# A change to a kernel

A Trainium2 kernel in Tile. Each change is traced through the code before it is run; then its result is given, and at the end why.

## The inputs

From the reference program:

~~~python
D_MODEL = 1024
BATCH = 1
SEQ = 512
DEPTH = 2
HEAD_DIM = 64
D_RNN = D_MODEL // 2
H_RNN = D_RNN // HEAD_DIM
RNN_BLOCK = D_RNN // H_RNN
CONV_W = 4
RG_C = 8.0
H_FOX = (D_MODEL // 2) // HEAD_DIM
FOX_W = H_FOX * HEAD_DIM
H_SB = D_MODEL // HEAD_DIM
SB_W = H_SB * HEAD_DIM
D_FF = 11 * D_MODEL // 4
Q_BLOCK = 128
RMS_EPS = 1e-6
N_EVEN = (DEPTH + 1) // 2
N_ODD = DEPTH // 2
HY_IN = 2 * D_RNN + 3 * FOX_W + H_FOX
HY_MIX = D_RNN + FOX_W
kernel_name = "hybrid_rglru_fox_stickbreak_macaron"
_drawn_inputs = setup_inputs
def setup_inputs(seed: int = 0) -> dict:
    key = jax.random.key(seed)
    ks = jax.random.split(key, 20)
    f32 = jnp.float32
    def nrm(k, shape, fan_in):
        return jax.random.normal(k, shape, f32) * (fan_in ** -0.5)
    a0 = jax.random.uniform(ks[9], (N_EVEN, D_RNN), f32, 0.9, 0.999)
    return {
        "x": jax.random.normal(ks[0], (BATCH, SEQ, D_MODEL), f32),
        "ffn_norm": 1.0 + 0.05 * jax.random.normal(ks[1], (DEPTH, 2, D_MODEL), f32),
        "ffn_w_in": nrm(ks[2], (DEPTH, 2, D_MODEL, 2 * D_FF), D_MODEL),
        "ffn_w_out": nrm(ks[3], (DEPTH, 2, D_FF, D_MODEL), D_FF),
        "mix_norm": 1.0 + 0.05 * jax.random.normal(ks[4], (DEPTH, D_MODEL), f32),
        "hy_w_in": nrm(ks[5], (N_EVEN, D_MODEL, HY_IN), D_MODEL),
        "rg_conv_w": nrm(ks[6], (N_EVEN, CONV_W, D_RNN), CONV_W),
        "rg_conv_b": 0.02 * jax.random.normal(ks[7], (N_EVEN, D_RNN), f32),
        "rg_gate_w": nrm(ks[8], (N_EVEN, 2, H_RNN, RNN_BLOCK, RNN_BLOCK), RNN_BLOCK),
        "rg_gate_b": 0.02 * jax.random.normal(ks[10], (N_EVEN, 2, D_RNN), f32),
        "rg_lambda": jnp.log(a0) - jnp.log1p(-a0),
        "fox_fgate_b": jax.random.uniform(ks[11], (N_EVEN, H_FOX), f32, 1.0, 4.0),
        "fox_qk_norm": 1.0 + 0.05 * jax.random.normal(ks[12], (N_EVEN, 2, HEAD_DIM), f32),
        "hy_w_out": nrm(ks[13], (N_EVEN, HY_MIX, D_MODEL), HY_MIX),
        "sb_w_qkv": nrm(ks[14], (N_ODD, D_MODEL, 3 * SB_W), D_MODEL),
        "sb_w_out": nrm(ks[15], (N_ODD, SB_W, D_MODEL), SB_W),
    }
def setup_inputs(seed=0):
    import zlib
    import numpy as np
    out = dict(_drawn_inputs(seed))
    spreads = {}
    factors = {'rg_conv_b': 2.729, 'rg_gate_b': 28.57, 'fox_qk_norm': 4.743}
    for name, (base, spread) in spreads.items():
        noise = np.random.default_rng([zlib.crc32(name.encode()), seed]).standard_normal(out[name].shape)
        drawn = base * np.exp(spread * noise) if base else spread * noise
        out[name] = __import__('jax').numpy.asarray(drawn.astype(out[name].dtype))
    for name, factor in factors.items():
        out[name] = (out[name] * factor).astype(out[name].dtype)
    return out
~~~

## The kernel

This version passes the check below. Lines that stand in the diff are not repeated here, as marked.

~~~python
from contextlib import ExitStack
import numpy as np
import concourse.bass as bass
import concourse.tile as tile
from concourse import mybir
from concourse._compat import with_exitstack
from concourse.masks import make_identity
F32 = mybir.dt.float32
F32R = mybir.dt.float32r
AF = mybir.ActivationFunctionType
ALU = mybir.AluOpType
AX = mybir.AxisListType
P = 128
S = 512
D = 1024
KT = D // P
DFF = 2816
NF = DFF // P
NB = S // P
HD = 64
H_FOX = 8
H_SB = 16
EPS = 1e-6
NEG = -1.0e30
PSUM = bass.MemoryType.PSUM
G0 = 0
CW0 = 48
CB0 = 64
GB0 = 68
LA0 = 76
QK0 = 80
FB0 = 82
NPAR = 83
@with_exitstack
def kernel_body(ctx: ExitStack, tc: tile.TileContext, x, par, ffn_in, ffn_out,
                      hy_ug, hy_qkv, hy_f, rg_w, hy_out, sb_qk, sb_v, sb_out, out):
    nc = tc.nc
    V, A, G, T, SY = nc.vector, nc.scalar, nc.gpsimd, nc.tensor, nc.sync
    const = ctx.enter_context(tc.tile_pool(name="const", bufs=1))
    state = ctx.enter_context(tc.tile_pool(name="state", bufs=1))
    wp = ctx.enter_context(tc.tile_pool(name="wp", bufs=1))
    ps = ctx.enter_context(tc.tile_pool(name="ps", bufs=1, space=PSUM))
    def psum(tag, bufs):
        return ps.tile([P, S], F32, tag=tag, bufs=bufs, name=tag)
    def pmm():
        return psum("mm", 4)
    par_sb = const.tile([P, NPAR], F32, name="par_sb")
    SY.dma_start(out=par_sb, in_=par)
    def pcol(c):
        return par_sb[:, c:c + 1]
    ident = const.tile([P, P], F32, name="ident")
    make_identity(nc, ident)
    identr = const.tile([P, P], F32R, name="identr")
    V.tensor_copy(out=identr, in_=ident)
    mhalf = const.tile([P, 16], F32, name="mhalf")
    V.memset(mhalf, -0.5)
    ones = const.tile([P, 1], F32, name="ones")
    V.memset(ones, 1.0)
    zero = const.tile([P, 1], F32, name="zero")
    V.memset(zero, 0.0)
    mask_c = const.tile([P, P], F32R, name="mask_c")
    mask_s = const.tile([P, P], F32R, name="mask_s")
# ... lines 63 to 88 stand in the diff
        A.activation(out=xh[k], in_=xT[k], func=AF.Identity, scale=gc)
        V.scalar_tensor_tensor(out=xl[k], in0=xT[k], scalar=gc, in1=xh[k].bitcast(F32),
                               op0=ALU.mult, op1=ALU.subtract)
        if k == 0:
# ... lines 93 to 99 stand in the diff
            T.matmul(out=pt[:, tb:tb + 1], lhsT=acc[0][:, tb * P:(tb + 1) * P], rhs=ones,
                     start=True, stop=True)
        rt = state.tile([P, NB], F32, tag="rt", bufs=2, name="rt")
        V.tensor_scalar(out=rt, in0=pt[:, :NB], scalar1=1.0 / D, scalar2=EPS, op0=ALU.mult, op1=ALU.add)
        G.tensor_tensor(out=rt, in0=rt, in1=mhalf[:, :NB], op=ALU.pow)
        pb = psum("t", 2)
        for tb in range(NB):
            T.transpose(out=pb[:, tb * P:(tb + 1) * P], in_=rt[:, tb:tb + 1].broadcast_to([P, P]),
                        identity=ident)
        rb = state.tile([P, S], F32, tag="rb", bufs=1, name="rb")
        A.copy(out=rb, in_=pb)
        return rt, rb
    def xp(k, sl=slice(None)):
# ... lines 113 to 126 stand in the diff
                a = gp.tile([P, S], F32, tag="a", bufs=2, name="a")
                b = gp.tile([P, S], F32, tag="b", bufs=2, name="b")
                V.tensor_tensor(out=a, in0=pa, in1=rb, op=ALU.mult)
                A.activation(out=a, in_=a, func=AF.Silu)
                V.tensor_tensor(out=b, in0=pb, in1=rb, op=ALU.mult)
                V.tensor_tensor(out=b, in0=b, in1=a, op=ALU.mult)
                h = gp.tile([P, S], F32R, name=f"gh{j}")
                l = gp.tile([P, S], F32R, name=f"gl{j}")
                A.copy(out=h, in_=b)
# ... lines 136 to 141 stand in the diff
                for c in range(0, NF, KT):
                    n = min(KT, NF - c)
                    w = split(ffn_out[f, d, :, c * P:(c + n) * P], n * P, "wo")
                    pairs += [(cols(w, k), (gh[c + k], gl[c + k])) for k in range(n)]
                mm3(po, pairs)
                V.scalar_tensor_tensor(out=xT[d], in0=po, scalar=0.5, in1=xT[d], op0=ALU.mult, op1=ALU.add)
                if last:
# ... lines 149 to 158 stand in the diff
        V.tensor_tensor(out=ww, in0=sm, in1=sm, op=ALU.mult)
        V.tensor_scalar(out=pp, in0=ww, scalar1=1.0 / 17.0, scalar2=None, op0=ALU.mult)
        for q in range(15, 2, -2):
            V.scalar_tensor_tensor(out=pp, in0=pp, scalar=1.0 / q, in1=ww, op0=ALU.add, op1=ALU.mult)
        V.scalar_tensor_tensor(out=sm, in0=pp, scalar=1.0, in1=sm, op0=ALU.add, op1=ALU.mult)
        V.tensor_scalar(out=sm, in0=sm, scalar1=2.0, scalar2=None, op0=ALU.mult)
    def hybrid(g_next):
# ... lines 166 to 199 stand in the diff
                proj(split(hy_ug[i], D, "wu"), pu)
                if i == 0:
                    rt, rb = rstd()
# ... lines 203 to 213 stand in the diff
                ch = wk("ch", F32R)[:, :S]
# ... lines 215 to 306 stand in the diff
                for pr in range(2):
                    h = mp.tile([P, S], F32R, tag=f"{dst[0]}h", bufs=3, name="qkh")
                    l = mp.tile([P, S], F32R, tag=f"{dst[0]}l", bufs=3, name="qkl")
                    g = gq[:, which:which + 1]
                    A.activation(out=h, in_=ptr[pr], func=AF.Identity, scale=g)
                    V.scalar_tensor_tensor(out=l, in0=ptr[pr], scalar=g, in1=h.bitcast(F32),
                                           op0=ALU.mult, op1=ALU.subtract)
                    dst[1][2 * half + pr] = (h, l)
            def v_unit(half):
                w = [split(hy_qkv[2, half, c], D, "wv") for c in range(2)]
                for tb in range(NB):
# ... lines 318 to 325 stand in the diff
                yp = y_tile()
                y.append(yp)
# ... lines 328 to 355 stand in the diff
            def out_proj(c, fin):
                for dq in range(4):
                    w = split(hy_out[c, dq], D, "who")
                    for dd in range(2):
                        d = 2 * dq + dd
                        po = pmm()
                        mm3(po, [(cols(w, k, dd * P, P, 256), y[4 * c + k]) for k in range(4)])
# ... lines 363 to 391 stand in the diff
                pt = psum("t", 2)
                for kb in range(b + 1):
                    T.transpose(out=pt[:, kb * P:(kb + 1) * P], in_=w[:, kb * P:(kb + 1) * P], identity=ident)
                cs = slice((b % 2) * P, (b % 2 + 1) * P)
                ptv = pt.rearrange("p (k q) -> p k q", q=P)[:, :b + 1]
                A.copy(out=th[:, :b + 1, cs], in_=ptv)
                V.tensor_tensor(out=tl[:, :b + 1, cs], in0=ptv, in1=th[:, :b + 1, cs].bitcast(F32),
                                op=ALU.subtract)
            q0 = half * 256
            n_mm = 3 * nk
            i = 0
            for kb in range(nk):
                vh, vl = v_of(kb)
                o = P if kb == nk - 1 else 0
                for l, r in ((vh, th), (vh, tl), (vl, th)):
                    T.matmul(out=po[:, q0 + o:q0 + 256], lhsT=l, rhs=r[:, kb, o:], start=(i == 0),
                             stop=(i == n_mm - 1), skip_group_check=True)
                    i += 1
        A.copy(out=yp[0][hs], in_=po[hs])
        V.tensor_tensor(out=yp[1][hs], in0=po[hs], in1=yp[0][hs].bitcast(F32), op=ALU.subtract)
    def stick(g_next):
        with ExitStack() as es:
            mp = es.enter_context(tc.tile_pool(name="sb", bufs=1))
            def wk(name, dt=F32):
# ... lines 416 to 421 stand in the diff
                nonlocal rt, rb
                for j in range(2):
                    pt = pmm()
# ... lines 425 to 434 stand in the diff
            def v_unit(q):
                w = [split(sb_v[q, c], D, "wv") for c in range(2)]
                for tb in range(NB):
                    pt = pmm()
                    mm3(pt[:, :256], [(xp(k, slice(tb * P, (tb + 1) * P)), cols(w[k // 4], k % 4, 0, 256, 256))
                                      for k in range(KT)])
                    h = mp.tile([P, 256], F32R, tag=f"vh{tb}", bufs=2, name="vh")
                    l = mp.tile([P, 256], F32R, tag=f"vl{tb}", bufs=2, name="vl")
                    A.activation(out=h, in_=pt[:, :256], func=AF.Identity, scale=rt[:, tb:tb + 1])
                    V.scalar_tensor_tensor(out=l, in0=pt[:, :256], scalar=rt[:, tb:tb + 1], in1=h.bitcast(F32),
                                           op0=ALU.mult, op1=ALU.subtract)
                    vv[q, tb] = (h, l)
            def sb_pair(p):
                yp = tuple(mp.tile([P, S], F32R, name=f"y{p}{c}") for c in "hl")
                y.append(yp)
                for hb in range(2):
                    hs = slice(hb * HD, (hb + 1) * HD)
                    def score(b, n):
                        sp = psum("s", 2)
                        bs = slice(b * P, n)
                        q, k = qk[p, 0], qk[p, 1]
                        mm3(sp[:, :n], [((q[0][hs, bs], q[1][hs, bs]), (k[0][hs, :n], k[1][hs, :n]))])
                        T.matmul(out=sp[:, bs], lhsT=identr, rhs=mask_s, start=False, stop=True,
                                 skip_group_check=True)
# ... lines 459 to 466 stand in the diff
                                             op0=ALU.mult, op1=ALU.add)
                        V.tensor_tensor(out=be, in0=be, in1=c[:, 1:n + 1], op=ALU.mult)
                        return be
                    weigh(mp, score, lambda kb: tuple(t[:, (p % 2) * P:(p % 2 + 1) * P] for t in vv[p // 2, kb]),
                          yp, hs)
            qk_tile(0)
            v_unit(0)
            for p in range(8):
                if p < 7:
                    qk_tile(p + 1)
                if p % 2 == 0 and p < 6:
                    v_unit(p // 2 + 1)
                sb_pair(p)
            for d in range(KT):
                w = split(sb_out[d], D, "wso")
                po = pmm()
# ... lines 483 to 497 stand in the diff
    stick(3)
    ffn(3, None, last=True)
def _layout(i):
    c = np.ascontiguousarray
    x = c(i["x"][0].T).reshape(KT, P, S)
    par = np.zeros((P, NPAR), np.float32)
    norms = [i["ffn_norm"][0, 0], i["ffn_norm"][0, 1], i["ffn_norm"][1, 0], i["ffn_norm"][1, 1],
             i["mix_norm"][0], i["mix_norm"][1]]
    for n, g in enumerate(norms):
        par[:, G0 + n * KT:G0 + (n + 1) * KT] = g.reshape(KT, P).T
    par[:, CW0:CW0 + 16] = i["rg_conv_w"][0].reshape(4, 4, P).transpose(2, 1, 0).reshape(P, 16)
    par[:, CB0:CB0 + 4] = i["rg_conv_b"][0].reshape(4, P).T
    par[:, GB0:GB0 + 8] = i["rg_gate_b"][0].reshape(8, P).T
    par[:, LA0:LA0 + 4] = i["rg_lambda"][0].reshape(4, P).T
    qk = i["fox_qk_norm"][0]
    par[:, QK0:QK0 + 2] = np.concatenate([qk, qk], axis=1).T
    par[:H_FOX, FB0] = i["fox_fgate_b"][0]
    w = i["ffn_w_in"].reshape(4, KT, P, 2, NF, P)
    ffn_in = c(w.transpose(0, 4, 3, 2, 1, 5)).reshape(4, NF, 2, P, D)
    w = i["ffn_w_out"].reshape(4, NF, P, KT, P)
    ffn_out = c(w.transpose(0, 3, 2, 1, 4)).reshape(4, KT, P, DFF)
    w = i["hy_w_in"][0]
    hy_ug = c(w[:, :1024].reshape(KT, P, 8, P).transpose(2, 1, 0, 3)).reshape(8, P, D)
    hy_qkv = c(w[:, 1024:2560].reshape(2, 4, P, 3, 2, 256).transpose(3, 4, 0, 2, 1, 5)).reshape(3, 2, 2, P, D)
    hy_f = c(w[:, 2560:].reshape(KT, P, H_FOX).transpose(1, 0, 2)).reshape(P, KT * H_FOX)
    rg_w = c(i["rg_gate_w"][0].reshape(2, 4, 2, HD, HD).transpose(2, 3, 0, 1, 4))
    hy_out = c(i["hy_w_out"][0].reshape(2, 4, P, 4, 256).transpose(0, 3, 2, 1, 4)).reshape(2, 4, P, D)
    w = i["sb_w_qkv"][0]
    sb_qk = c(w[:, :2048].reshape(KT, P, 2, 8, P).transpose(3, 2, 1, 0, 4)).reshape(8, 2, P, D)
    sb_v = c(w[:, 2048:].reshape(2, 4, P, 4, 256).transpose(3, 0, 2, 1, 4)).reshape(4, 2, P, D)
    sb_out = c(i["sb_w_out"][0].reshape(KT, P, KT, P).transpose(2, 1, 0, 3)).reshape(KT, P, D)
    return [x, par, ffn_in, ffn_out, hy_ug, hy_qkv, hy_f, rg_w, hy_out, sb_qk, sb_v, sb_out]
def kernel(**inputs):
    import concourse.bacc as _bacc
    from concourse.bass_utils import run_bass_kernel_spmd as _run
    nc = _bacc.Bacc("TRN2", target_bir_lowering=False, num_devices=1)
    arrays, args = {}, []
    for n, a in enumerate(_layout({k: np.asarray(v) for k, v in inputs.items()})):
        arrays[f"in_{n}_dram"] = a
        args.append(nc.dram_tensor(f"in_{n}_dram", a.shape, mybir.dt.from_np(a.dtype), kind="ExternalInput").ap())
    args.append(nc.dram_tensor("out_0_dram", (KT, P, S), F32, kind="ExternalOutput").ap())
    with tile.TileContext(nc, schedule_with_timeline_sim=True) as tc:
        kernel_body(tc, *args)
    r = _run(nc, [arrays], core_ids=[0])
    got = r.results[0]["out_0_dram"]
    return np.ascontiguousarray(got.reshape(D, S).T).reshape(1, S, D)
~~~

## The check

Each version is built for the chip and then run in the instruction-level simulator with its race detector on. The run must end, and the outputs must be finite and agree with the reference within bounds. A version can fail by a data race, a semaphore race, a deadlock, NaN or inf, wrong values, a read of memory that it has not written, or a refusal by the build. The simulator fills memory that was never written with NaN and refuses most reads of bytes that still belong to an earlier tile. Tile gives a tile its slot at its first write; tiles of one tag take their slots in the order in which the code first writes them, while other ready work may be reordered; a deadlock over slots is found when the kernel is built. The race detector takes semaphore waits and drains, with what follows from them, as order. Queue order serves between TensorE's matmuls and transposes, except in the row-tile case below; on another engine it does not order a compute instruction's write after an earlier compute instruction's read, whatever the distance. It also counts as data races, when nothing orders them, two engines on one PSUM bank and 32-partition quadrant, reads included; two matmuls from different row tiles of one tiling mode into one bank and quadrant; and two Pool instructions in which different Q7 cores both read or both write the same 16 partitions, the cores being counted from each operand's start partition. A wait on an engine's compute instruction covers its earlier compute instructions. Most reads of SBUF or PSUM bytes last written under another tensor's name are refused, padding included.

## Change 1, to the kernel above

~~~diff
--- before.py
+++ after.py
@@ -63,26 +63,34 @@
     xT = [state.tile([P, S], F32, name=f"x{k}") for k in range(KT)]
     xh = [None] * KT
     xl = [None] * KT
-    def split(src, n, name):
+    def split(src, n, name, between=None):
         raw = wp.tile([P, D], F32, tag="raw", bufs=3, name="raw_" + name)
         hi = wp.tile([P, D], F32R, tag="hi", bufs=4, name="hi_" + name)
         lo = wp.tile([P, D], F32R, tag="lo", bufs=4, name="lo_" + name)
-        SY.dma_start(out=raw[:, :n], in_=src)
-        A.copy(out=hi[:, :n], in_=raw[:, :n])
-        V.tensor_tensor(out=lo[:, :n], in0=raw[:, :n], in1=hi[:, :n].bitcast(F32), op=ALU.subtract)
+        step = n if between is None else n // len(between)
+        for i, c in enumerate(range(0, n, step)):
+            cs = slice(c, c + step)
+            SY.dma_start(out=raw[:, cs], in_=src[:, cs])
+            if between is not None:
+                between[i]()
+            A.copy(out=hi[:, cs], in_=raw[:, cs])
+            V.tensor_tensor(out=lo[:, cs], in0=raw[:, cs], in1=hi[:, cs].bitcast(F32), op=ALU.subtract)
         return hi, lo
-    def mm3(pt, pairs):
+    def mm3(pt, pairs, start=True):
         n = len(pairs)
         for i, ((ah, al), (bh, bl)) in enumerate(pairs):
-            T.matmul(out=pt, lhsT=ah, rhs=bh, start=(i == 0), stop=False)
+            T.matmul(out=pt, lhsT=ah, rhs=bh, start=(start and i == 0), stop=False)
             T.matmul(out=pt, lhsT=ah, rhs=bl, start=False, stop=False)
             T.matmul(out=pt, lhsT=al, rhs=bh, start=False, stop=(i == n - 1))
     def cols(w, k, c0=0, n=P, width=P):
         return tuple(t[:, k * width + c0:k * width + c0 + n] for t in w)
     acc = [None]
-    def prep(k, g):
+    def prep(k, g, first=False):
         sq = state.tile([P, S], F32, tag="sq", bufs=1, name="sq")
-        A.activation(out=sq, in_=xT[k], func=AF.Square)
+        if first:
+            G.tensor_tensor(out=sq, in0=xT[k], in1=xT[k], op=ALU.mult)
+        else:
+            A.activation(out=sq, in_=xT[k], func=AF.Square)
         xh[k] = state.tile([P, S], F32R, tag=f"xh{k}", name=f"xh{k}")
         xl[k] = state.tile([P, S], F32R, tag=f"xl{k}", name=f"xl{k}")
         gc = pcol(G0 + g * KT + k)
@@ -93,7 +101,7 @@
             acc[0] = state.tile([P, S], F32, tag="acc", bufs=1, name="acc")
             G.tensor_copy(out=acc[0], in_=sq)
         else:
-            G.tensor_tensor(out=acc[0], in0=acc[0], in1=sq, op=ALU.add)
+            (V if first else G).tensor_tensor(out=acc[0], in0=acc[0], in1=sq, op=ALU.add)
     def rstd(need_bcast=True):
         pt = psum("t", 2)
         for tb in range(NB):
@@ -113,14 +121,14 @@
         return (xh[k][:, sl], xl[k][:, sl])
     def proj(w, pt):
         mm3(pt, [(cols(w, k), xp(k)) for k in range(KT)])
-    def ffn(f, g_next, last=False):
+    def ffn(f, g_next, last=False, between=None):
         with ExitStack() as es:
             gp = es.enter_context(tc.tile_pool(name=f"ffn{f}", bufs=1))
             gh, gl = [], []
             rb = None
             for j in range(NF):
                 pa, pb = pmm(), pmm()
-                proj(split(ffn_in[f, j, 0], D, "wa"), pa)
+                proj(split(ffn_in[f, j, 0], D, "wa", between if j == 0 else None), pa)
                 if j == 0:
                     _, rb = rstd()
                 proj(split(ffn_in[f, j, 1], D, "wb"), pb)
@@ -136,6 +144,8 @@
                 V.tensor_tensor(out=l, in0=b, in1=h.bitcast(F32), op=ALU.subtract)
                 gh.append(h)
                 gl.append(l)
+                if f == 0 and j == 3:
+                    channel_consts()
             for d in range(KT):
                 po = pmm()
                 pairs = []
@@ -149,10 +159,21 @@
                     SY.dma_start(out=out[d], in_=xT[d])
                 else:
                     prep(d, g_next)
-    def log1p_exp(sp, sm, n, wk):
-        w = wk("l1w")
-        p = wk("l1p")
-        pp, ww = p[:n[0], :n[1]], w[:n[0], :n[1]]
+    kap = const.tile([P, 4], F32, name="kap")
+    gq = const.tile([P, 2], F32, name="gq")
+    def channel_consts():
+        t4 = [const.tile([P, 4], F32, name=f"t4{i}") for i in range(4)]
+        la = par_sb[:, LA0:LA0 + 4]
+        A.activation(out=t4[0], in_=la, func=AF.Abs)
+        A.activation(out=t4[1], in_=t4[0], func=AF.Sigmoid)
+        A.activation(out=kap, in_=t4[0], func=AF.Sigmoid, scale=-1.0)
+        log1p_exp(t4[1], kap, t4[2], t4[3])
+        V.tensor_scalar(out=t4[0], in0=la, scalar1=-1.0, scalar2=0.0, op0=ALU.mult, op1=ALU.max)
+        V.tensor_tensor(out=kap, in0=kap, in1=t4[0], op=ALU.add)
+        V.tensor_scalar(out=kap, in0=kap, scalar1=-4.0, scalar2=None, op0=ALU.mult)
+        V.tensor_scalar(out=gq[:, 0:1], in0=pcol(QK0), scalar1=HD ** -0.5, scalar2=None, op0=ALU.mult)
+        V.tensor_copy(out=gq[:, 1:2], in_=pcol(QK0 + 1))
+    def log1p_exp(sp, sm, ww, pp):
         V.tensor_scalar(out=sp, in0=sp, scalar1=1.0, scalar2=None, op0=ALU.add)
         V.reciprocal(out=sp, in_=sp)
         V.tensor_tensor(out=sm, in0=sm, in1=sp, op=ALU.mult)
@@ -166,34 +187,21 @@
         with ExitStack() as es:
             mp = es.enter_context(tc.tile_pool(name="hy", bufs=1))
             def wk(name, dt=F32):
-                return mp.tile([P, S + 4], dt, tag="wk", bufs=11, name=name)
-            kap = mp.tile([P, 4], F32, name="kap")
-            sp4 = mp.tile([P, 4], F32, name="sp4")
-            la = par_sb[:, LA0:LA0 + 4]
-            ab4 = mp.tile([P, 4], F32, name="ab4")
-            A.activation(out=ab4, in_=la, func=AF.Abs)
-            A.activation(out=sp4, in_=ab4, func=AF.Sigmoid)
-            A.activation(out=kap, in_=ab4, func=AF.Sigmoid, scale=-1.0)
-            log1p_exp(sp4, kap, (P, 4), wk)
-            V.tensor_scalar(out=ab4, in0=la, scalar1=-1.0, scalar2=0.0, op0=ALU.mult, op1=ALU.max)
-            V.tensor_tensor(out=kap, in0=kap, in1=ab4, op=ALU.add)
-            V.tensor_scalar(out=kap, in0=kap, scalar1=-4.0, scalar2=None, op0=ALU.mult)
-            gq = mp.tile([P, 2], F32, name="gq")
-            V.tensor_scalar(out=gq[:, 0:1], in0=pcol(QK0), scalar1=HD ** -0.5, scalar2=None, op0=ALU.mult)
-            V.tensor_copy(out=gq[:, 1:2], in_=pcol(QK0 + 1))
-            wg_raw = wp.tile([P, 2, 4, P], F32, tag="raw", bufs=3, name="wg_raw")
-            G.memset(wg_raw, 0.0)
-            for hb in range(2):
-                sl = slice(hb * HD, (hb + 1) * HD)
-                SY.dma_start(out=wg_raw[sl, :, :, sl], in_=rg_w[hb])
-            wg_h = mp.tile([P, 2, 4, P], F32R, tag="th", bufs=2, name="wg_h")
-            wg_l = mp.tile([P, 2, 4, P], F32R, tag="tl", bufs=2, name="wg_l")
-            A.copy(out=wg_h, in_=wg_raw)
-            V.tensor_tensor(out=wg_l, in0=wg_raw, in1=wg_h.bitcast(F32), op=ALU.subtract)
+                return mp.tile([P, S + 4], dt, tag="wk", bufs=10, name=name)
+            rt = rb = None
             y = []
-            rt = rb = None
             def y_tile():
-                return tuple(mp.tile([P, S], F32R, tag="y", bufs=12, name="y") for _ in range(2))
+                return tuple(mp.tile([P, S], F32R, tag="y", bufs=16, name="y") for _ in range(2))
+            wg = []
+            def gate_weights():
+                raw = wp.tile([P, 2, 4, P], F32, tag="raw", bufs=3, name="wg_raw")
+                G.memset(raw, 0.0)
+                for hb in range(2):
+                    sl = slice(hb * HD, (hb + 1) * HD)
+                    SY.dma_start(out=raw[sl, :, :, sl], in_=rg_w[hb])
+                wg.extend(mp.tile([P, 2, 4, P], F32R, tag=f"t{c}1", name=f"wg{c}") for c in "hl")
+                A.copy(out=wg[0], in_=raw)
+                V.tensor_tensor(out=wg[1], in0=raw, in1=wg[0].bitcast(F32), op=ALU.subtract)
             def rnn_in(i):
                 nonlocal rt, rb
                 pu = pmm()
@@ -203,11 +211,15 @@
                 pg = pmm()
                 proj(split(hy_ug[4 + i], D, "wgt"), pg)
                 u = wk("u")
-                V.memset(u[:, 0:3], 0.0)
+                G.memset(u[:, 0:3], 0.0)
                 V.tensor_tensor(out=u[:, 3:3 + S], in0=pu, in1=rb, op=ALU.mult)
+                gs = wk("gs")[:, :S]
+                V.tensor_tensor(out=gs, in0=pg, in1=rb, op=ALU.mult)
+                return u, gs
+            def rnn_conv(i, u):
                 xc = wk("xc")[:, :S]
-                V.tensor_scalar(out=xc, in0=u[:, 3:3 + S], scalar1=pcol(CW0 + 4 * i + 3),
-                                scalar2=pcol(CB0 + i), op0=ALU.mult, op1=ALU.add)
+                A.activation(out=xc, in_=u[:, 3:3 + S], func=AF.Identity, scale=pcol(CW0 + 4 * i + 3),
+                             bias=pcol(CB0 + i))
                 for j in range(3):
                     V.scalar_tensor_tensor(out=xc, in0=u[:, j:j + S], scalar=pcol(CW0 + 4 * i + j), in1=xc,
                                            op0=ALU.mult, op1=ALU.add)
@@ -215,92 +227,104 @@
                 cl = wk("cl", F32R)[:, :S]
                 A.copy(out=ch, in_=xc)
                 V.tensor_tensor(out=cl, in0=xc, in1=ch.bitcast(F32), op=ALU.subtract)
-                gs = wk("gs")[:, :S]
+                return xc, ch, cl
+            def rnn_gelu(gs):
                 ge = wk("ge")[:, :S]
-                V.tensor_tensor(out=gs, in0=pg, in1=rb, op=ALU.mult)
                 A.activation(out=ge, in_=gs, func=AF.Square)
                 V.tensor_scalar(out=ge, in0=ge, scalar1=0.044715, scalar2=1.0, op0=ALU.mult, op1=ALU.add)
                 V.tensor_tensor(out=ge, in0=ge, in1=gs, op=ALU.mult)
                 A.activation(out=ge, in_=ge, func=AF.Sigmoid, scale=2.0 * (2.0 / np.pi) ** 0.5)
                 V.tensor_tensor(out=ge, in0=ge, in1=gs, op=ALU.mult)
-                return xc, ch, cl, ge
+                return ge
             def rnn_rec(i, xc, ch, cl, ge):
                 pr, pi = pmm(), pmm()
                 for g, pt in ((0, pr), (1, pi)):
-                    mm3(pt, [((wg_h[:, g, i], wg_l[:, g, i]), (ch, cl))])
+                    mm3(pt, [((wg[0][:, g, i], wg[1][:, g, i]), (ch, cl))])
                 r = wk("r")[:, :S]
                 ig = wk("ig")[:, :S]
                 A.activation(out=r, in_=pr, func=AF.Sigmoid, bias=pcol(GB0 + i))
                 A.activation(out=ig, in_=pi, func=AF.Sigmoid, bias=pcol(GB0 + 4 + i))
                 A.activation(out=r, in_=r, func=AF.Tanh, scale=kap[:, i:i + 1])
+                V.tensor_tensor(out=ig, in0=ig, in1=xc, op=ALU.mult)
                 rec = wk("rec")[:, :S]
                 a = wk("dec")[:, :S]
                 V.tensor_scalar(out=rec, in0=r, scalar1=-1.0, scalar2=1.0, op0=ALU.mult, op1=ALU.add)
                 V.reciprocal(out=rec, in_=rec)
                 V.scalar_tensor_tensor(out=a, in0=r, scalar=1.0, in1=rec, op0=ALU.add, op1=ALU.mult)
                 A.activation(out=r, in_=r, func=AF.Sqrt, scale=-4.0)
-                V.tensor_tensor(out=r, in0=r, in1=rec, op=ALU.mult)
-                V.tensor_tensor(out=ig, in0=ig, in1=xc, op=ALU.mult)
+                V.tensor_tensor(out=ig, in0=ig, in1=rec, op=ALU.mult)
                 V.tensor_tensor(out=r, in0=r, in1=ig, op=ALU.mult)
-                hs = wk("hs")[:, :S]
-                V.tensor_tensor_scan(out=hs, data0=a, data1=r, initial=0.0, op0=ALU.mult, op1=ALU.add)
-                V.tensor_tensor(out=hs, in0=hs, in1=ge, op=ALU.mult)
+                V.tensor_tensor_scan(out=rec, data0=a, data1=r, initial=0.0, op0=ALU.mult, op1=ALU.add)
+                V.tensor_tensor(out=rec, in0=rec, in1=ge, op=ALU.mult)
                 yh, yl = y_tile()
-                A.copy(out=yh, in_=hs)
-                V.tensor_tensor(out=yl, in0=hs, in1=yh.bitcast(F32), op=ALU.subtract)
+                A.copy(out=yh, in_=rec)
+                V.tensor_tensor(out=yl, in0=rec, in1=yh.bitcast(F32), op=ALU.subtract)
                 y.append((yh, yl))
-            nch = mp.tile([H_FOX, S], F32R, name="nch")
-            ncl = mp.tile([H_FOX, S], F32R, name="ncl")
-            ci = mp.tile([P, NB, H_FOX], F32, name="ci")
+            R2 = 32 + H_FOX
+            ncs = mp.tile([R2, S], F32R, name="ncs")
+            sel = mp.tile([R2, H_FOX], F32R, name="sel")
+            msel = mp.tile([R2, H_FOX], F32R, name="msel")
             def forget():
                 n = H_FOX
                 w = split(hy_f, KT * n, "wf")
                 pf = pmm()
                 mm3(pf[:n], [(cols(w, k, 0, n, n), xp(k)) for k in range(KT)])
                 xf = wk("xf")[:n, :S]
-                sp = wk("fsp")[:n, :S]
-                sm = wk("fsm")[:n, :S]
                 V.tensor_tensor(out=xf, in0=pf[:n], in1=rb[:n], op=ALU.mult)
-                V.tensor_scalar(out=xf, in0=xf, scalar1=par_sb[:n, FB0:FB0 + 1], scalar2=None, op0=ALU.add)
-                A.activation(out=sp, in_=xf, func=AF.Abs)
+                A.activation(out=xf, in_=xf, func=AF.Identity, bias=par_sb[:n, FB0:FB0 + 1])
+                pc = psum("t", 2)
+                for tb in range(NB):
+                    T.transpose(out=pc[:, tb * n:(tb + 1) * n], in_=xf[:, tb * P:(tb + 1) * P],
+                                identity=ident[:n, :n])
+                w5 = wk("f5")
+                ft, sp, sm, ww, pp = (w5[:, 32 * q:32 * q + 32] for q in range(5))
+                V.tensor_copy(out=ft, in_=pc[:, :NB * n])
+                A.activation(out=sp, in_=ft, func=AF.Abs)
                 A.activation(out=sm, in_=sp, func=AF.Sigmoid, scale=-1.0)
                 A.activation(out=sp, in_=sp, func=AF.Sigmoid)
-                log1p_exp(sp, sm, (n, S), wk)
-                V.tensor_scalar(out=xf, in0=xf, scalar1=-1.0, scalar2=0.0, op0=ALU.mult, op1=ALU.max)
-                V.tensor_tensor(out=sm, in0=sm, in1=xf, op=ALU.add)
-                ncr = wk("ncr")[:n, :S]
-                V.tensor_tensor_scan(out=ncr, data0=ones[:n].broadcast_to([n, S]), data1=sm, initial=0.0,
+                log1p_exp(sp, sm, ww, pp)
+                V.tensor_scalar(out=ft, in0=ft, scalar1=-1.0, scalar2=0.0, op0=ALU.mult, op1=ALU.max)
+                nl = wk("nl")[:, :NB * R2].rearrange("p (b r) -> p b r", r=R2)
+                G.memset(nl, 0.0)
+                for o in (0, 32):
+                    V.tensor_tensor(out=nl[:, :, o:o + n], in0=ft.rearrange("p (b r) -> p b r", r=n),
+                                    in1=sm.rearrange("p (b r) -> p b r", r=n), op=ALU.add)
+                pn = psum("t", 2)
+                for tb in range(NB):
+                    T.transpose(out=pn[:R2, tb * P:(tb + 1) * P], in_=nl[:, tb], identity=ident)
+                nf = wk("nf")[:R2, :S]
+                V.tensor_tensor_scan(out=nf, data0=ones[:R2].broadcast_to([R2, S]), data1=pn[:R2], initial=0.0,
                                      op0=ALU.mult, op1=ALU.add)
-                A.copy(out=nch, in_=ncr)
-                V.tensor_tensor(out=ncl, in0=ncr, in1=nch.bitcast(F32), op=ALU.subtract)
-                pc = psum("t", 2)
-                for tb in range(NB):
-                    T.transpose(out=pc[:, tb * n:(tb + 1) * n], in_=ncr[:, tb * P:(tb + 1) * P],
-                                identity=ident[:n, :n])
-                V.tensor_scalar(out=ci.rearrange("p b h -> p (b h)"), in0=pc[:, :NB * n], scalar1=-1.0,
-                                scalar2=None, op0=ALU.mult)
+                A.copy(out=ncs, in_=nf)
+                V.tensor_tensor(out=ncs[32:R2], in0=nf[32:R2], in1=ncs[32:R2].bitcast(F32), op=ALU.subtract)
+                G.memset(sel.bitcast(F32), 0.0)
+                for o in (0, 32):
+                    V.tensor_copy(out=sel[o:o + n], in_=ident[o:o + n, o:o + n])
+                V.tensor_scalar(out=msel, in0=sel.bitcast(F32), scalar1=-1.0, scalar2=None, op0=ALU.mult)
             qT, kT, vv = {}, {}, {}
             def tok_proj(w, tb):
                 pt = pmm()
                 mm3(pt[:, :256], [(xp(k, slice(tb * P, (tb + 1) * P)), cols(w[k // 4], k % 4, 0, 256, 256))
                                   for k in range(KT)])
-                return pt
+                return pt[:, :256]
+            def heads(t):
+                return t.rearrange("p (h e) -> p h e", e=HD)
             def qk_unit(half, which, dst):
                 w = [split(hy_qkv[which, half, c], D, "wqk") for c in range(2)]
                 ptr = [psum("t", 2) for _ in range(2)]
                 for tb in range(NB):
                     pt = tok_proj(w, tb)
-                    q = wk("q")[:, :256]
-                    sq = wk("qs")[:, :256]
-                    A.activation(out=q, in_=pt[:, :256], func=AF.Identity, scale=rt[:, tb:tb + 1])
-                    V.tensor_tensor(out=sq, in0=q, in1=q, op=ALU.mult)
+                    t = wk("q")
+                    q, sq = t[:, :256], t[:, 256:512]
+                    rc = rt[:, tb:tb + 1]
+                    A.activation(out=sq, in_=pt, func=AF.Square, scale=rc)
                     ss = mp.tile([P, 4], F32, tag="ss", bufs=4, name="ss")
-                    V.tensor_reduce(out=ss, in_=sq.rearrange("p (h e) -> p h e", e=HD), axis=AX.X, op=ALU.add)
+                    V.tensor_reduce(out=ss, in_=heads(sq), axis=AX.X, op=ALU.add)
                     V.tensor_scalar(out=ss, in0=ss, scalar1=1.0 / HD, scalar2=EPS, op0=ALU.mult, op1=ALU.add)
                     G.tensor_tensor(out=ss, in0=ss, in1=mhalf[:, :4], op=ALU.pow)
-                    V.tensor_tensor(out=q.rearrange("p (h e) -> p h e", e=HD),
-                                    in0=q.rearrange("p (h e) -> p h e", e=HD),
-                                    in1=ss.unsqueeze(2).broadcast_to([P, 4, HD]), op=ALU.mult)
+                    V.tensor_scalar(out=ss, in0=ss, scalar1=rc, scalar2=None, op0=ALU.mult)
+                    V.tensor_tensor(out=heads(q), in0=heads(pt), in1=ss.unsqueeze(2).broadcast_to([P, 4, HD]),
+                                    op=ALU.mult)
                     for pr in range(2):
                         T.transpose(out=ptr[pr][:, tb * P:(tb + 1) * P], in_=q[:, pr * P:(pr + 1) * P],
                                     identity=ident)
@@ -318,8 +342,8 @@
                     pt = tok_proj(w, tb)
                     h = mp.tile([P, 256], F32R, name=f"vh{half}{tb}")
                     l = mp.tile([P, 256], F32R, name=f"vl{half}{tb}")
-                    A.activation(out=h, in_=pt[:, :256], func=AF.Identity, scale=rt[:, tb:tb + 1])
-                    V.scalar_tensor_tensor(out=l, in0=pt[:, :256], scalar=rt[:, tb:tb + 1], in1=h.bitcast(F32),
+                    A.activation(out=h, in_=pt, func=AF.Identity, scale=rt[:, tb:tb + 1])
+                    V.scalar_tensor_tensor(out=l, in0=pt, scalar=rt[:, tb:tb + 1], in1=h.bitcast(F32),
                                            op0=ALU.mult, op1=ALU.subtract)
                     vv[half, tb] = (h, l)
             def fox_pair(p):
@@ -328,28 +352,23 @@
                 for hb in range(2):
                     h = 2 * p + hb
                     hs = slice(hb * HD, (hb + 1) * HD)
-                    pn = psum("t", 2)
-                    for i, t in enumerate((nch, ncl)):
-                        T.matmul(out=pn, lhsT=identr[:H_FOX, h:h + 1].broadcast_to([H_FOX, P]), rhs=t,
-                                 start=(i == 0), stop=(i == 1))
-                    nb = wk("ncb")[:, :S]
-                    A.copy(out=nb, in_=pn)
                     def score(b, n):
                         sp = psum("s", 2)
                         bs = slice(b * P, n)
                         q, k = qT[p], kT[p]
-                        mm3(sp[:, :n], [((q[0][hs, bs], q[1][hs, bs]), (k[0][hs, :n], k[1][hs, :n]))])
-                        T.matmul(out=sp[:, bs], lhsT=identr, rhs=mask_c, start=False, stop=True,
+                        T.matmul(out=sp[:, :n], lhsT=sel[:, h:h + 1].broadcast_to([R2, P]), rhs=ncs[:, :n],
+                                 start=True, stop=False)
+                        T.matmul(out=sp[:, :n], lhsT=ncs[:, bs], rhs=msel[:, h:h + 1].broadcast_to([R2, n]),
+                                 start=False, stop=False)
+                        T.matmul(out=sp[:, bs], lhsT=identr, rhs=mask_c, start=False, stop=False,
                                  skip_group_check=True)
+                        mm3(sp[:, :n], [((q[0][hs, bs], q[1][hs, bs]), (k[0][hs, :n], k[1][hs, :n]))], False)
                         sc = wk("sc")[:, :n]
-                        V.scalar_tensor_tensor(out=sc, in0=nb[:, :n], scalar=ci[:, b, h:h + 1], in1=sp[:, :n],
-                                               op0=ALU.add, op1=ALU.add)
                         m = mp.tile([P, 2], F32, tag="m", bufs=4, name="m")
-                        V.tensor_reduce(out=m[:, 0:1], in_=sc, axis=AX.X, op=ALU.max)
-                        V.tensor_scalar(out=m[:, 0:1], in0=m[:, 0:1], scalar1=-1.0, scalar2=None, op0=ALU.mult)
-                        A.activation(out=sc, in_=sc, func=AF.Exp, bias=m[:, 0:1], accum_out=m[:, 1:2])
+                        V.tensor_reduce(out=m[:, 0:1], in_=sp[:, :n], axis=AX.X, op=ALU.max, negate=True)
+                        A.activation(out=sc, in_=sp[:, :n], func=AF.Exp, bias=m[:, 0:1], accum_out=m[:, 1:2])
                         V.reciprocal(out=m[:, 1:2], in_=m[:, 1:2])
-                        V.tensor_scalar(out=sc, in0=sc, scalar1=m[:, 1:2], scalar2=None, op0=ALU.mult)
+                        A.activation(out=sc, in_=sc, func=AF.Identity, scale=m[:, 1:2])
                         return sc
                     weigh(mp, score, lambda kb: tuple(t[:, (p % 2) * P:(p % 2 + 1) * P] for t in vv[p // 2, kb]),
                           yp, hs)
@@ -363,29 +382,46 @@
                         V.tensor_tensor(out=xT[d], in0=po, in1=xT[d], op=ALU.add)
                         if fin:
                             prep(d, g_next)
-            st = rnn_in(0)
+            st = {}
+            def r_in(i):
+                st[i] = rnn_in(i)
+            def r_conv(i):
+                u, gs = st[i]
+                st[i] = rnn_conv(i, u) + (rnn_gelu(gs),)
+            def r_rec(i):
+                rnn_rec(i, *st.pop(i))
+            r_in(0)
             forget()
-            for i in range(4):
-                nxt = rnn_in(i + 1) if i < 3 else None
-                rnn_rec(i, *st)
-                st = nxt
-            for half in range(2):
-                qk_unit(half, 0, ("q", qT))
-                qk_unit(half, 1, ("k", kT))
-                v_unit(half)
-                if half == 0:
-                    fox_pair(0)
+            gate_weights()
+            r_conv(0)
+            r_in(1)
+            r_rec(0)
+            r_conv(1)
+            r_in(2)
+            r_rec(1)
+            r_conv(2)
+            r_in(3)
+            r_rec(2)
+            r_conv(3)
+            qk_unit(0, 0, ("q", qT))
+            r_rec(3)
+            qk_unit(0, 1, ("k", kT))
+            v_unit(0)
+            fox_pair(0)
+            qk_unit(1, 0, ("q", qT))
+            qk_unit(1, 1, ("k", kT))
             fox_pair(1)
-            out_proj(0, False)
+            v_unit(1)
             fox_pair(2)
             fox_pair(3)
+            out_proj(0, False)
             out_proj(1, True)
-    def weigh(mp, score, v_of, yp, hs):
+    def weigh(mp, score, v_of, yp, hs, pt_bufs=1):
         po = pmm()
         for half in range(2):
             nk = 2 * half + 2
-            th = mp.tile([P, NB, 256], F32R, tag="th", bufs=2, name="th")
-            tl = mp.tile([P, NB, 256], F32R, tag="tl", bufs=2, name="tl")
+            th = mp.tile([P, nk, 256], F32R, tag=f"th{half}", bufs=pt_bufs, name="th")
+            tl = mp.tile([P, nk, 256], F32R, tag=f"tl{half}", bufs=pt_bufs, name="tl")
             for b in (2 * half, 2 * half + 1):
                 n = (b + 1) * P
                 w = score(b, n)
@@ -416,6 +452,7 @@
                 return mp.tile([P, S + 4], dt, tag="wk", bufs=11, name=name)
             y = []
             rt = rb = None
+            rs = mp.tile([P, 2, NB], F32, name="rs")
             qk = {}
             vv = {}
             def qk_tile(p):
@@ -425,10 +462,14 @@
                     proj(split(sb_qk[p, j], D, "wqk"), pt)
                     if rb is None:
                         rt, rb = rstd()
-                    t = wk("qk")[:, :S]
+                        V.tensor_scalar(out=rs[:, 0], in0=rt, scalar1=HD ** -0.5, scalar2=None, op0=ALU.mult)
+                        V.tensor_scalar(out=rs[:, 1], in0=rt, scalar1=-HD ** -0.5, scalar2=None, op0=ALU.mult)
                     h = mp.tile([P, S], F32R, tag=f"qk{j}h", bufs=2, name="qkh")
                     l = mp.tile([P, S], F32R, tag=f"qk{j}l", bufs=2, name="qkl")
-                    V.tensor_tensor(out=t, in0=pt, in1=rb, op=ALU.mult)
+                    t = pt
+                    if j == 1:
+                        t = wk("qk")[:, :S]
+                        V.tensor_tensor(out=t, in0=pt, in1=rb, op=ALU.mult)
                     A.copy(out=h, in_=t)
                     V.tensor_tensor(out=l, in0=t, in1=h.bitcast(F32), op=ALU.subtract)
                     qk[p, j] = (h, l)
@@ -459,8 +500,8 @@
                         be = wk("be")[:, :n]
                         nb = wk("nb")[:, :n]
                         c = wk("c")
-                        A.activation(out=nb, in_=sp[:, :n], func=AF.Sigmoid, scale=-HD ** -0.5)
-                        A.activation(out=be, in_=sp[:, :n], func=AF.Sigmoid, scale=HD ** -0.5)
+                        A.activation(out=nb, in_=sp[:, :n], func=AF.Sigmoid, scale=rs[:, 1, b:b + 1])
+                        A.activation(out=be, in_=sp[:, :n], func=AF.Sigmoid, scale=rs[:, 0, b:b + 1])
                         G.memset(c[:, n:n + 1], 1.0)
                         V.tensor_tensor_scan(out=c[:, 0:n][:, ::-1], data0=nb[:, ::-1],
                                              data1=zero.broadcast_to([P, n]), initial=1.0,
@@ -483,15 +524,18 @@
                 mm3(po, [(cols(w, k), y[k]) for k in range(KT)])
                 V.tensor_tensor(out=xT[d], in0=po, in1=xT[d], op=ALU.add)
                 prep(d, g_next)
-    for k in range(KT):
-        SY.dma_start(out=xT[k], in_=x[k])
-        prep(k, 0)
+    def load_x(k0):
+        def go():
+            for k in (k0, k0 + 1):
+                SY.dma_start(out=xT[k], in_=x[k])
+                prep(k, 0, first=True)
+        return go
     for m, op in ((mask_c, ALU.is_ge), (mask_s, ALU.is_gt)):
         mf = state.tile([P, S], F32, tag="sq", bufs=1, name="mf")[:, :P]
         G.memset(mf, 0.0)
         G.affine_select(out=mf, in_=mf, pattern=[[-1, P]], compare_op=op, fill=NEG, base=0, channel_multiplier=1)
         V.tensor_copy(out=m, in_=mf)
-    ffn(0, 4)
+    ffn(0, 4, between=[load_x(k) for k in range(0, KT, 2)])
     hybrid(1)
     ffn(1, 2)
     ffn(2, 5)
~~~

### Trace

1. The hunks, in order.
- `split`: optional `between`, four column chunks of `raw`/`hi`/`lo`. `mm3` gains `start`. `prep` gains `first` (GpSimd square into tag `sq`).
- `acc` add moves to VectorE when `first`.
- `ffn` passes `between` at j=0.
- `channel_consts()` is called at f=0, j=3.
- `kap`, `gq`, `t4` move to pool `const`; `log1p_exp` takes its scratch as arguments.
- `hybrid`: `wk` 11→10, `y` 12→16, gate weights on tags `th1`/`tl1`.
- `rnn_in`: GpSimd memset of `u`, `gs` earlier, first conv tap on ScalarE.
- `rnn_rec` reuses `rec`; `forget` builds `ncs` [40,512], `sel`, `msel`, two `t` banks; `qk_unit` reads `pt` twice.
- `v_unit`: same slices.
- `fox_pair.score`: two new matmuls and the mask ahead of `mm3` in bank `s`; softmax reads PSUM.
- New call order; `weigh` tags `th0/th1/tl0/tl1`, one buffer each.
- `stick`: `rs`, unscaled q, pointer scales.
- `load_x` inside the first `split`; the mask loop now comes first.

2. Start-up. `step = 1024 // 4 = 256`, so c = 0, 256, 512, 768 and `between[0..3]` load x0–1, x2–3, x4–5, x6–7. All eight `xh`/`xl` exist before `proj` runs. Tag `sq` (one slot) goes mf, mf, sq0…sq7, and each tile's last reader (`V.tensor_copy(out=m, in_=mf)`, then the `acc` copy or add) needs no later `sq`. The added GpSimd squares sit beside memset, `affine_select` and `tensor_copy`, all starting at partition 0, so each core stays on its own 16 partitions.

3. `channel_consts`. `kap` and `gq` are written during `ffn(0)` and first read in `hybrid`. The mapping sp=`t4[1]`, sm=`kap`, ww=`t4[2]`, pp=`t4[3]` repeats the removed block; `ww` and `pp` are written by the first two printed lines before being read.

4. Can `wk` with 10 slots run out? After `r_conv(0)`: xc, ch, cl, ge (4). `r_in(1)` adds u, gs (6). `r_rec(0)` adds r, ig, rec, dec: exactly 10, and ch, cl are already free after the gate matmuls. The middle trips repeat this. Last trip: 4 live, four `q` tiles each freed by their transposes, then `r_rec(3)` peaks at 8. No cycle.

5. Other tags. `y`: 4 + 4 pairs = 16 tiles against `bufs=16`, so the late `out_proj(0, False)` holds nothing up. `qh`/`kh` have 3 slots; the fourth tile, in `qk_unit(1, …)`, needs pair 0 freed, and `fox_pair(0)` precedes it. `wg` is [P,2,4,128] = 4 KiB on `th1`/`tl1`, the size of [P,4,256]; its last reader is `r_rec(3)`, before the first `weigh`. `vv[1, kb]` is first needed by p=2, after `v_unit(1)`. Space in `hy`: +8 KiB (`y`), −2 (`wk`), −4 (16→12 KiB for th/tl), −2 (`nch`,`ncl`→`ncs`): net about zero.

6. `rnn_rec` values: r·(xc·ig·rec) is the earlier product regrouped. The scan writes `rec` after `a` and `ig` have consumed it, and reads only `a` and `r`.

7. `forget`. `pc[:, 0:32]` is filled by four transposes of 8 columns; `ft` copies those 32. `nl` is [128,4,40], zeroed by `G.memset(nl, 0.0)`, then columns 0:8 and 32:40 get the softplus. `pn[:40]` is written for all 512 columns. The scan takes one PSUM input. `ncs` rows 0–7 hold the high part, 8–31 zero, 32–39 the remainder; both SBUF inputs of that subtraction start at partition 32. `sel` is fully written: memset, then two 8×8 identities. Whether a float32 memset through `sel.bitcast(F32)`, or a step-0 `rhs`, is accepted for a float32r matmul, the Trainium skill does not say; this stays an open chance of refusal.

8. Score values. Matmul 1 gives nc[key] (high + low), matmul 2 adds −nc[query]; this equals the old `nb + ci`. Matmul 1 has `start=True` over `sp[:, :n]`, so every later write accumulates, the mask included. The VectorE max and the ScalarE Exp on `sp` are chained through `bias=m[:, 0:1]`, which keeps the two engines off the bank at once. In `qk_unit`, ScalarE's Square of `pt` precedes VectorE's read through `ss`; `ss·rc` restores the row scale.

9. Do different row tiles write one `s` bank? The writers of `sp`:
- M1 `lhsT=sel[:, h:h + 1]…`, `rhs=ncs[:, :n]`: partitions 0–39.
- M2 `lhsT=ncs[:, bs]`: partitions 0–39.
- M3 `lhsT=identr`: 128 rows, columns `bs` only.
- M4–M6 `q[0][hs, bs]` etc.: partitions 0–63 for hb=0, 64–127 for hb=1.

The Trainium skill, "TensorE: Matmul & The Clock Gate", says rows are selected in strips of 32 and the row position follows the operands' start partition. Forty rows span two strips, the same 64-row footprint as a head's q·k matmul. For h=0 all partial matmuls sit at row 0: one tile. For h=1, M1 and M2 sit at row 0 and M4–M6 at row 64, all writing 128 output partitions of one bank. The old `score` had one partial tile per bank, and the old 8-row matmuls went to their own `t` bank.

10. What orders M2 before M4 at h=1? M4's operands come from `qk_unit`, finished earlier, so their waits cover no matmul of this score. No other engine touches `sp` between M1 and M6. Only queue order remains, and the check excludes it across row tiles. The Trainium skill, "PSUM — Partial Sum Buffer", states that different row tiles may not access one bank at the same time and that software has to synchronise them. M3 stands between them but is neither a wait nor a drain. At b=0, n=128, it covers all the columns; at b=1, n=256, it covers 128:256 only, so columns 0:128 pass from M2 directly to M4; at b=3, columns 0:384 do. Whether a full-array matmul separates two tiled ones, the Trainium skill does not say. The pair M2/M4 is unordered by the check's terms for heads 1, 3, 5, 7.

11. `stick`. `rs` is written at p=0, j=0, before any score. Score partitions are the queries of block b, and `rt[:, b]` is their scale, so `rs[:, ·, b]` replaces both `rb` on q and `HD ** -0.5`. The mask −1e30 times a factor near 0.125 stays finite and saturates the sigmoid. With one buffer per `th{half}`, each tile is freed by its own matmuls before the next head writes it.

12. Weighing. Slots, space, values and first writes close. Open: a possible refusal over the float32r operands of step 7, which the printed lines cannot establish, and the row-tile pair of step 10, present on every schedule from `fox_pair(0)`, hb=1. Only M3 could close the latter, if the detector takes the change of tiling mode as order. The forecast is a data race on bank `s` between the 40-row matmuls at row 0 and the q·k matmuls at row 64.

Verdict before the run: it fails with a data race (chance of passing: 33 in 100).

### Result

The version failed with a data race.

~~~text
PsumBankConflict: PSUM bank conflict (core 0): PE WRITE(s_3655) and the earlier PE WRITE(s_3655) both use PSUM bank 6, partitions 0-31, and nothing orders them: the earlier instruction is PE instruction #2190 and engine PE is only synchronized with PE instructions through #2175. PSUM collision: two Tensor Engine matmuls from different row tiles (stationary operands at SBUF partitions 0 and 64, tiling mode 64x128) write the same PSUM bank quadrant (partitions 0-127 and 0-127) without ordering. The PE array runs different row tiles of one tiling mode concurrently; on trn2 this is NRT error 1004 (PSUM_COLLISION) at 4 or more fp32 columns per matmul and silently wrong sums at 1-2 columns.
Prior Instruction I-3657 :  PE Matmult out=[dt.float32@s_3655_set:[[512, 128], [1, 128]]] in=[dt.float32r@msel_2559_set+1:[[8, 40], [0, 128]], dt.float32r@ncs_2557_set:[[512, 40], [1, 128]]] start_tensor_calc=False stop_tensor_calc=False tile_size=(64, 128) tile_position=(0, 0) 
Current Instruction I-3659 :  PE Matmult out=[dt.float32@s_3655_set:[[512, 128], [1, 128]]] in=[dt.float32r@qkh_3415_set+32768:[[512, 64], [1, 128]], dt.float32r@qkh_3225_set+32768:[[512, 64], [1, 128]]] start_tensor_calc=False stop_tensor_calc=False tile_size=(64, 128) tile_position=(64, 0) 
~~~

## Trying a fix

Step 10 found it: I-3657 is M2 (`ncs` by `msel`, offset 1, so h=1), 40 rows at (0, 0); I-3659 is the first q·k matmul at (64, 0), both mode (64, 128) in bank 6. The repair must give M1 and M2 the full array, like the mask.

~~~diff
--- before.py
+++ after.py
@@ -261,5 +261,5 @@
                 V.tensor_tensor(out=yl, in0=rec, in1=yh.bitcast(F32), op=ALU.subtract)
                 y.append((yh, yl))
-            R2 = 32 + H_FOX
+            R2 = P
             ncs = mp.tile([R2, S], F32R, name="ncs")
             sel = mp.tile([R2, H_FOX], F32R, name="sel")
@@ -297,5 +297,6 @@
                                      op0=ALU.mult, op1=ALU.add)
                 A.copy(out=ncs, in_=nf)
-                V.tensor_tensor(out=ncs[32:R2], in0=nf[32:R2], in1=ncs[32:R2].bitcast(F32), op=ALU.subtract)
+                V.tensor_tensor(out=ncs[32:32 + n], in0=nf[32:32 + n], in1=ncs[32:32 + n].bitcast(F32),
+                                op=ALU.subtract)
                 G.memset(sel.bitcast(F32), 0.0)
                 for o in (0, 32):
~~~

With 128 rows M1 and M2 share no tiling mode with q·k; the base already put the full-array mask beside those matmuls. `nl` grows to 512 columns, inside its 516-column slot, and SBUF is reserved per partition anyway. The added rows are written zeros, so the products keep their values. Left over are full-array matmuls before tiled ones and any fault that this race hid, such as wrong values later; passing is likely. Chance of passing: 84 in 100.

The patched version passed the check.

The run confirms that the reported pair is gone and shows no second fault; the patched version was not run on a chip. The patch cures the fault, since M1 and M2 now fill the array, and adds no wait. It gives up only the 40-row operands. The slice `ncs[32:32 + n]` is rows 32 to 39, the same rows as before the patch. The full array was one repair and not, as the try's "must" has it, the only one: the kernel before the change kept the forget term's matmuls in a `t` bank of their own. `score` in `stick` needs no mending: q·k is its one partial tile.

## Why change 1 failed

The rule is the one that the message gives: two matmuls from different row tiles of one tiling mode that write one bank and quadrant must be ordered. Before the change the q·k matmuls were the only partial tile in `sp`; the forget term went through a `t` bank.

Harm on a chip is unsettled (not run): such pairs collide there, but the 128-row mask matmul stands between these two.

The trace in hindsight. One detail of step 3 is false, without effect on the verdict: `kap` is first read inside `channel_consts`, by `log1p_exp` and the `in0=kap` lines, and only its final value is first read in `hybrid`. Steps 9 and 10 decided the case and hold; step 9 inferred the 64-row footprint, and the message's tile size confirms it.

Two doubts are settled. The mask matmul is not order for the detector: the report comes at b=0, where it covers all 128 columns, not first at b=1. The refusal feared in step 7 did not occur: the build accepted the memset through `sel.bitcast(F32)` and the step-0 `rhs`, and the patched version keeps both. Step 11's "near 0.125" was an estimate of a data-dependent scale.

To carry over. When a matmul with fewer than 128 contraction rows writes a PSUM bank that other matmuls also write, list the row count and start partition of every matmul that writes the bank, for each value of the head slice. Two tiles of one mode at different rows that write one bank and quadrant need a wait or an explicit drain between them; otherwise one of them can, for example, go to another bank, to the other's rows, or to the full array by padding to 128 rows.
